# A change to a kernel

A Trainium2 kernel in Tile. Each change is traced through the code before it is run; then its result is given, and at the end why.

## The inputs

From the reference program:

~~~python
D_MODEL = 1024
BATCH = 1
SEQ = 256
DEPTH = 2
PLE_DIM = 256
D_FF = 2816
NORM_EPS = 1e-6
NEG_INF = -1e30
NUM_BUCKETS = 32
MAX_DISTANCE = 128
A_HEADS = 4
A_HEAD_DIM = 64
A_QBLOCK = 128
B_HEADS = 8
B_GROUPS = 2
B_REP = B_HEADS // B_GROUPS
B_HEAD_DIM = 64
B_CMP_LEN = 32
B_CMP_STRIDE = 16
B_CMP_HIDDEN = 256
B_SEL_BLOCK = 64
B_SEL_TOPK = 16
B_WINDOW = 512
B_QBLOCK = 64
B_SEL_FORCE = 1e6
C_HEADS = 8
C_GROUPS = 2
C_REP = C_HEADS // C_GROUPS
C_HEAD_DIM = 64
C_WINDOW = 128
C_QBLOCK = 128
A_WIDTH = A_HEADS * 2 * A_HEAD_DIM
B_WIDTH = B_HEADS * B_HEAD_DIM
B_KV = B_GROUPS * B_HEAD_DIM
C_WIDTH = C_HEADS * C_HEAD_DIM
C_KV = C_GROUPS * C_HEAD_DIM
N_BIAS_HEADS = A_HEADS + B_HEADS + C_HEADS
IN_SPLITS = (A_WIDTH, A_WIDTH, A_WIDTH,
             B_WIDTH, B_KV, B_KV, B_KV, B_KV, B_KV, B_KV, 3 * B_HEADS,
             C_WIDTH, C_KV, C_KV,
             D_MODEL, D_MODEL, D_MODEL)
kernel_name = "hybrid_diff_nsa_swa_macaron_trunk"
def setup_inputs(seed: int = 0) -> dict:
    key = jax.random.key(seed)
    ks = jax.random.split(key, 20)
    def nrm(k, shape, scale):
        return jax.random.normal(k, shape, jnp.float32) * scale
    return {
        'x': nrm(ks[0], (BATCH, SEQ, D_MODEL), 1.0),
        'p': nrm(ks[1], (DEPTH, BATCH, SEQ, PLE_DIM), 1.0),
        'norm_g': 1.0 + nrm(ks[2], (DEPTH, 4, D_MODEL), 0.05),
        'ffn1_wi': nrm(ks[3], (DEPTH, D_MODEL, 2 * D_FF), D_MODEL ** -0.5),
        'ffn1_wo': nrm(ks[4], (DEPTH, D_FF, D_MODEL), D_FF ** -0.5),
        'w_in': nrm(ks[5], (DEPTH, D_MODEL, D_IN), D_MODEL ** -0.5),
        'diff_lambda': nrm(ks[6], (DEPTH, 4, A_HEAD_DIM), 0.1),
        'diff_subln': 1.0 + nrm(ks[7], (DEPTH, 2 * A_HEAD_DIM), 0.05),
        'nsa_cmp_pos': nrm(ks[8], (DEPTH, 2, B_CMP_LEN, B_HEAD_DIM), 0.1),
        'nsa_cmp_w1': nrm(ks[9], (DEPTH, 2, B_CMP_LEN * B_HEAD_DIM, B_CMP_HIDDEN), (B_CMP_LEN * B_HEAD_DIM) ** -0.5),
        'nsa_cmp_w2': nrm(ks[10], (DEPTH, 2, B_CMP_HIDDEN, B_HEAD_DIM), B_CMP_HIDDEN ** -0.5),
        'swa_sinks': nrm(ks[11], (DEPTH, C_HEADS), 0.5),
        'w_branch': nrm(ks[12], (DEPTH, 3, A_WIDTH, D_MODEL), A_WIDTH ** -0.5),
        'w_out': nrm(ks[13], (DEPTH, D_MODEL, D_MODEL), D_MODEL ** -0.5),
        'ffn2_wi': nrm(ks[14], (DEPTH, D_MODEL, 2 * D_FF), D_MODEL ** -0.5),
        'ffn2_wo': nrm(ks[15], (DEPTH, D_FF, D_MODEL), D_FF ** -0.5),
        'w_ple': nrm(ks[16], (DEPTH, PLE_DIM, D_MODEL), PLE_DIM ** -0.5),
        'w_ple_gate': nrm(ks[17], (DEPTH, D_MODEL, D_MODEL), D_MODEL ** -0.5),
        'rel_bias': nrm(ks[18], (NUM_BUCKETS, N_BIAS_HEADS), 0.5),
        'final_norm': 1.0 + nrm(ks[19], (D_MODEL,), 0.05),
    }
def setup_inputs(seed=0):
    import zlib
    import numpy as np
    out = dict(_drawn_inputs(seed))
    spreads = {}
    factors = {'nsa_cmp_pos': 3.125, 'swa_sinks': 6.608}
    for name, (base, spread) in spreads.items():
        noise = np.random.default_rng([zlib.crc32(name.encode()), seed]).standard_normal(out[name].shape)
        drawn = base * np.exp(spread * noise) if base else spread * noise
        out[name] = jnp.asarray(drawn.astype(out[name].dtype))
    for name, factor in factors.items():
        out[name] = (out[name] * factor).astype(out[name].dtype)
    return out
~~~

## The kernel

This version passes the check below.

~~~python
import math
from contextlib import ExitStack
import numpy as np
import concourse.bass as bass
import concourse.tile as tile
from concourse import mybir
from concourse._compat import with_exitstack
F32 = mybir.dt.float32
F32R = mybir.dt.float32r
AF = mybir.ActivationFunctionType
ALU = mybir.AluOpType
AX = mybir.AxisListType
D, SEQ, DEPTH = 1024, 256, 2
PLE, DFF = 256, 2816
EPS = 1e-6
NEG = -1e30
NT = SEQ // 128
NK = D // 128
NF = DFF // 128
FG = DFF // 256
BUCKETS, MAXDIST = 32, 128
NB = 20
REV = 384
SUB = 1024
SKEW = 8
AHEAD = 2
RAWS = 4
WBUFS = 6
PACE_A, PACE_B, PACE_C = 0.75, 0.7, 0.6
def _head_order():
    a = [0, 1, 2, 3]
    b = [4 + 4 * g + 2 * pr + par for g in range(2) for par in range(2) for pr in range(2)]
    c = [12 + 4 * g + 2 * pr + par for g in range(2) for par in range(2) for pr in range(2)]
    return a + b + c
def _in_columns():
    sizes = [512, 512, 512, 512, 128, 128, 128, 128, 128, 128, 24, 512, 128, 128, 1024, 1024, 1024]
    names = "aq ak av bq bkc bvc bks bvs bkw bvw bg cq ck cv ga gb gc".split()
    at, pos = {}, 0
    for n, s in zip(names, sizes):
        at[n] = np.arange(pos, pos + s)
        pos += s
    gates = at["bg"].reshape(2, 2, 2, 3).transpose(3, 0, 2, 1).reshape(-1)
    cols = {
        "A0": np.concatenate([at["aq"][:256], at["ak"][:256]]),
        "A1": np.concatenate([at["aq"][256:], at["ak"][256:]]),
        "A2": at["av"],
        "Bk": np.concatenate([at["bkc"], at["bvc"], at["bks"], at["bkw"]]),
        "Bv": np.concatenate([at["bvs"], at["bvw"], gates]),
        "Bq": at["bq"],
        "Ck": np.concatenate([at["ck"], at["cv"]]),
        "Cq": at["cq"],
    }
    for b in "abc":
        for c in range(2):
            cols[f"g{b}{c}"] = at["g" + b][512 * c:512 * c + 512]
    return cols
def _subs(w, per):
    k, n = w.shape
    return w.reshape(k // (128 * per), per, 128, n).transpose(0, 2, 1, 3).reshape(-1, 128, per * n)
def _stream(i, x):
    cols = _in_columns()
    win = x["w_in"][i]
    def ffn(n, wi, wo):
        for f in range(FG):
            s = slice(256 * f, 256 * f + 256)
            yield f"{n}{f}", _subs(np.concatenate([wi[:, :DFF][:, s], wi[:, DFF:][:, s]], 1), 2)
        for c in range(2):
            yield f"{n}o{c}", _subs(wo[:, 512 * c:512 * c + 512], 2)
    def branch(b):
        for c in range(2):
            n = f"g{'abc'[b]}{c}"
            yield n, _subs(win[:, cols[n]], 2)
            yield f"br{b}{c}", _subs(x["w_branch"][i, b][:, 512 * c:512 * c + 512], 2)
    yield from ffn("f", x["ffn1_wi"][i], x["ffn1_wo"][i])
    for n in ("A0", "A1", "A2", "Ck", "Cq", "Bk", "Bq"):
        yield n, _subs(win[:, cols[n]], SUB // len(cols[n]))
    yield "w1", np.concatenate([_subs(x["nsa_cmp_w1"][i, kv], 4) for kv in range(2)], 0)
    yield from branch(0)
    yield from branch(2)
    yield from branch(1)
    for c in range(2):
        yield f"wo{c}", _subs(x["w_out"][i][:, 512 * c:512 * c + 512], 2)
    yield from ffn("F", x["ffn2_wi"][i], x["ffn2_wo"][i])
    for c in range(2):
        yield f"pp{c}", _subs(x["w_ple"][i][:, 512 * c:512 * c + 512], 2)
    for c in range(2):
        yield f"pg{c}", _subs(x["w_ple_gate"][i][:, 512 * c:512 * c + 512], 2)
def _layout(x):
    cols = _in_columns()
    xt = x["x"].reshape(NT, 128, NK, 128).transpose(0, 3, 2, 1).reshape(NT, 128, D)
    g = np.concatenate([x["norm_g"].reshape(DEPTH * 4, D), x["final_norm"].reshape(1, D)], 0)
    w2 = x["nsa_cmp_w2"].reshape(DEPTH, 2, 2, 128, 64).transpose(0, 3, 1, 2, 4)
    w2 = np.concatenate([w2[:, :, 0, :, None].repeat(2, 3).reshape(DEPTH, 128, 256),
                         w2[:, :, 1].reshape(DEPTH, 128, 128)], 2)
    pos = x["nsa_cmp_pos"].reshape(DEPTH, 2, 2, 8, 128).transpose(0, 4, 1, 2, 3).reshape(DEPTH, 128, 32)
    sinks = x["swa_sinks"].reshape(DEPTH, 2, 2, 2).transpose(0, 1, 3, 2).reshape(DEPTH, 8)
    return {
        "x": x["x"].reshape(SEQ, D),
        "xt": xt,
        "wbv": np.stack([x["w_in"][i][:, cols["Bv"]].reshape(NK, 128, 280).transpose(1, 0, 2).reshape(128, -1)
                         for i in range(DEPTH)]),
        "w2": w2,
        "pos": pos,
        "pT": x["p"].reshape(DEPTH, SEQ, 2, 128).transpose(0, 3, 2, 1).reshape(DEPTH, 128, 2 * SEQ),
        "ngt": g.reshape(-1, NK, 128).transpose(2, 0, 1).reshape(128, -1),
        "gfin": x["final_norm"].reshape(1, D),
        "lamp": x["diff_lambda"].reshape(DEPTH, 256),
        "subln": x["diff_subln"].T,
        "sinks": sinks,
        "relb": x["rel_bias"][:, _head_order()],
    }
def _constants():
    u = np.arange(REV)
    dist = 255 - u
    n = np.maximum(dist, 0)
    nf = np.maximum(n, 1).astype(np.float32)
    big = 16 + (np.log(nf / np.float32(16)) / np.float32(math.log(MAXDIST / 16)) * np.float32(16)).astype(np.int32)
    bucket = np.where(n < 16, n, np.minimum(big, BUCKETS - 1))
    onehot = (bucket[None, :] == np.arange(BUCKETS)[:, None]).astype(np.float32)
    dead = np.zeros((NB, REV), np.float32)
    dead[:, dist < 0] = NEG
    dead[12:, dist >= 128] = NEG
    ql, t, m = np.arange(128)[:, None, None], np.arange(2)[None, :, None], np.arange(16)[None, None, :]
    cmask = ((128 * t + ql - 16 * m - 31 >= 0) & (m < 15)).astype(np.float32).reshape(128, 32)
    return {"onehot": onehot, "dead": dead, "cmask": cmask, "ident": np.eye(128, dtype=np.float32),
            "fold": np.tile(np.eye(32, dtype=np.float32), (2, 1))}
class Flow:
    def __init__(self):
        self.side, self.pace, self.due = None, 0.0, 0.0
    def start(self, side, pace):
        self.side, self.pace, self.due = side, pace, 0.0
    def tick(self):
        if self.side is not None:
            self.due += self.pace
            while self.due >= 1.0:
                self.due -= 1.0
                if next(self.side, self) is self:
                    self.side = None
                    return
    def join(self):
        if self.side is not None:
            for _ in self.side:
                pass
            self.side = None
@with_exitstack
def trunk(ctx: ExitStack, tc: tile.TileContext, a: dict, out: bass.AP, index: list):
    nc = tc.nc
    PS = bass.MemoryType.PSUM
    flow = Flow()
    base = ctx.enter_context(tc.tile_pool(name="base", bufs=1))
    psum = ctx.enter_context(tc.tile_pool(name="psum", bufs=1, space=PS))
    dram = ctx.enter_context(tc.tile_pool(name="dram", bufs=1, space=bass.MemoryType.DRAM))
    def bank(tag, bufs, name):
        return psum.tile([128, 512], F32, tag=tag, bufs=bufs, name=name)
    def mm_bank(name):
        return bank("mm", 2, name)
    def tp_bank(name):
        return bank("tp", 3, name)
    def y_bank(name):
        return bank("y", 1, name)
    def blk(name):
        return base.tile([128, 2, NK, 128], F32R, tag="blk", bufs=6, name=name)
    def stage(name="stage"):
        return base.tile([128, 512], F32, tag="stage", bufs=4, name=name)
    def sub(o, x, y):
        nc.vector.tensor_tensor(o, x, y, op=ALU.subtract)
    def split(hi, lo, src, scale=None):
        if scale is None:
            nc.scalar.activation(hi, src, AF.Copy)
            sub(lo, src, hi.bitcast(F32))
        else:
            nc.scalar.activation(hi, src, AF.Copy, scale=scale)
            nc.vector.scalar_tensor_tensor(lo, src, scale, hi.bitcast(F32), op0=ALU.mult, op1=ALU.subtract)
    def mul3(ps, xh, xl, wh, wl, start, stop):
        nc.tensor.matmul(ps, xh, wh, start=start, stop=False)
        nc.tensor.matmul(ps, xh, wl, start=False, stop=False)
        nc.tensor.matmul(ps, xl, wh, start=False, stop=stop)
    def transposes(ps, srcs):
        w = srcs[0].shape[-1]
        for k, s in enumerate(srcs):
            p = s.shape[0]
            nc.tensor.transpose(ps[:w, k * p:(k + 1) * p], s, ident[:p, :p])
    queue = []
    class Weights:
        def __init__(self, width, pieces, per):
            self.width, self.per = width, per
            self.tiles = [None] * len(pieces)
            self.at = [len(queue) + j for j in range(len(pieces))]
            queue.extend((self, j, src, n) for j, (src, n) in enumerate(pieces))
        def __call__(self, k):
            j = k // self.per
            fetch(self.at[j] + AHEAD + 1)
            hi, lo = self.tiles[j]
            s = slice((k % self.per) * self.width, (k % self.per + 1) * self.width)
            return hi[:, s], lo[:, s]
    fetched = [0]
    def fetch(n):
        while fetched[0] < min(n, len(queue)):
            w, j, src, width = queue[fetched[0]]
            w.tiles[j] = load(src, width, 2 if fetched[0] < 4 else 1)
            fetched[0] += 1
    def load(src, n, parts=1):
        raw = base.tile([128, SUB], F32, tag="raw", bufs=RAWS, name="raw")
        hi = base.tile([128, SUB], F32R, tag="wh", bufs=WBUFS, name="wh")
        lo = base.tile([128, SUB], F32R, tag="wl", bufs=WBUFS, name="wl")
        for p in range(parts):
            s = slice(p * n // parts, (p + 1) * n // parts)
            nc.sync.dma_start(raw[:, s], src[:, s])
            split(hi[:, s], lo[:, s], raw[:, s])
        return hi, lo
    where, pos = {}, 0
    for i, n, c in index:
        where[i, n] = (pos, c)
        pos += c
    def streamed(i, name, width):
        p, c = where[i, name]
        return Weights(width, [(a["wst"][p + j], SUB) for j in range(c)], SUB // width)
    def product(lhs, nk, done, name, w, skew=SKEW):
        def run():
            ps = [None] * NT
            for step in range(nk + skew):
                for t, k in ((0, step), (1, step - skew)):
                    if 0 <= k < nk:
                        wh, wl = w(k)
                        if k == 0:
                            ps[t] = mm_bank(f"{name}{t}")
                        xh, xl = lhs(t, k)
                        mul3(ps[t][:, :w.width], xh, xl, wh, wl, k == 0, k == nk - 1)
                        if k == nk - 1:
                            done(t, ps[t])
                        flow.tick()
        return run
    class Norm:
        def __init__(self, row):
            self.row = row
            self.stat = [stats[:, row, t, :] for t in range(NT)]
            self.T = [None] * NT
        def turned(self, t, k, src):
            if self.T[t] is None:
                self.T[t] = blk("nT")
            T, n = self.T[t], src.shape[-1] // 128
            for m in range(n):
                nc.scalar.activation(T[:, 0, k + m, :], src[:, 128 * m:128 * m + 128], AF.Copy, scale=ngt[:, self.row, k + m:k + m + 1])
            for m in range(n):
                nc.vector.scalar_tensor_tensor(T[:, 1, k + m, :], src[:, 128 * m:128 * m + 128], ngt[:, self.row, k + m:k + m + 1],
                                               T[:, 0, k + m, :].bitcast(F32), op0=ALU.mult, op1=ALU.subtract)
        def turn(self, t, c):
            ps = tp_bank("nt")
            transposes(ps, [h[:, t, 512 * c + 128 * k:512 * c + 128 * k + 128] for k in range(4)])
            self.turned(t, 4 * c, ps)
        def square(self, t, c):
            sq = stage("sq")
            nc.scalar.activation(sq, h[:, t, 512 * c:512 * c + 512], AF.Square, accum_out=self.stat[t][:, c:c + 1])
        def finish(self, t):
            st = self.stat[t]
            nc.vector.tensor_scalar(st[:, 2:3], st[:, 0:1], 1.0 / D, EPS, op0=ALU.mult, op1=ALU.add)
            nc.vector.scalar_tensor_tensor(st[:, 2:3], st[:, 1:2], 1.0 / D, st[:, 2:3], op0=ALU.mult, op1=ALU.add)
            nc.gpsimd.tensor_tensor(st[:, 3:4], st[:, 2:3], mhalf[:, 0:1], op=ALU.pow)
            nc.vector.tensor_scalar(st[:, 4:5], st[:, 3:4], 0.5, None, op0=ALU.mult)
            nc.vector.tensor_scalar(st[:, 5:6], st[:, 3:4], 0.125, None, op0=ALU.mult)
        def r(self, t):
            return self.stat[t][:, 3:4]
        def half(self, t):
            return self.stat[t][:, 4:5]
        def eighth(self, t):
            return self.stat[t][:, 5:6]
        def lhs(self, t, k):
            return self.T[t][:, 0, k, :], self.T[t][:, 1, k, :]
    def residual(norm, c, scale, final=False):
        s = slice(512 * c, 512 * c + 512)
        def done(t, ps):
            nc.vector.scalar_tensor_tensor(h[:, t, s], ps, scale(t), h[:, t, s], op0=ALU.mult, op1=ALU.add)
            if not final:
                norm.turn(t, c)
            norm.square(t, c)
            if c == 1:
                norm.finish(t)
            if final:
                finish(t, c, norm.r(t))
        return done
    last = []
    def finish(t, c, r):
        if not last:
            last.append(base.tile([128, SUB], F32, tag="raw", bufs=RAWS, name="gfin"))
            nc.sync.dma_start(last[0], rows(a["gfin"], [[1, D]]))
            last.append(base.tile([128, NT, 512], F32, tag="blk", bufs=6, name="hg"))
        gfin, hg = last
        if c == 0:
            nc.vector.tensor_tensor(hg[:, t], h[:, t, :512], gfin[:, :512], op=ALU.mult)
        else:
            y = [stage("out") for _ in range(2)]
            nc.scalar.activation(y[0], hg[:, t], AF.Copy, scale=r)
            nc.vector.scalar_tensor_tensor(y[1], h[:, t, 512:], r, gfin[:, 512:], op0=ALU.mult, op1=ALU.mult)
            for k in range(2):
                nc.sync.dma_start(out[t * 128:(t + 1) * 128, 512 * k:512 * k + 512], y[k])
    def ffn(i, n, norm, after, aside=None):
        pool = None
        gT, held = [None] * NT, {}
        def begin():
            nonlocal pool
            pool = phase("ffn")
            for t in range(NT):
                gT[t] = pool.tile([128, 2, NF, 128], F32R, name=f"gT{t}")
        def gated(f):
            def done(t, ps):
                if f % 2 == 0:
                    held[t] = pool.tile([128, 2, 256], F32, tag="gated", bufs=4, name="gated")
                act = pool.tile([128, 256], F32, tag="act", bufs=3, name="act")
                nc.scalar.activation(act, ps[:, :256], AF.Silu, scale=norm.r(t))
                nc.vector.tensor_tensor(held[t][:, f % 2, :], act, ps[:, 256:], op=ALU.mult)
                if f % 2 or f == FG - 1:
                    first, m = f - f % 2, 2 * (f % 2 + 1)
                    ps = tp_bank("gt")
                    transposes(ps, [held[t][:, k // 2, (k % 2) * 128:(k % 2 + 1) * 128] for k in range(m)])
                    split(gT[t][:, 0, 2 * first:2 * first + m, :], gT[t][:, 1, 2 * first:2 * first + m, :],
                          ps[:, :m * 128].rearrange("p (k q) -> p k q", k=m))
            return done
        yield begin
        for f in range(FG):
            yield product(norm.lhs, NK, gated(f), "ff", streamed(i, f"{n}{f}", 512))
            if aside and f == 5:
                yield lambda: aside(pool)
        for c in range(2):
            yield product(lambda t, k: (gT[t][:, 0, k, :], gT[t][:, 1, k, :]), NF, after(c), "fo", streamed(i, f"{n}o{c}", 512))
    def attention(i, norm, after):
        pool = None
        merged = [None] * NT
        def begin():
            nonlocal pool
            pool = phase("attn")
            for t in range(NT):
                merged[t] = pool.tile([128, D], F32, name=f"merged{t}")
        def heads(name):
            return blk(name).rearrange("p x (k t) q -> p x k (t q)", k=4)
        def toT(dst, t, blocks, srcs):
            ps = tp_bank("qt")
            transposes(ps, srcs)
            v = ps[:, :len(srcs) * 128].rearrange("p (k q) -> p k q", q=128)
            ts = slice(t * 128, (t + 1) * 128)
            split(dst[:, 0, blocks, ts], dst[:, 1, blocks, ts], v)
        def scores(name, q, qb, t, key):
            ps = [psum.tile([128, 2, 256], F32, tag="s", bufs=2, name=name) for _ in range(2)]
            for m in range(2):
                for x, y in ((0, 0), (0, 1), (1, 0)):
                    for par in range(2):
                        r = slice(64 * par, 64 * par + 64)
                        kk = key(y, r, m)
                        o = ps[par][:, m, :math.prod(kk.shape[1:])]
                        if len(kk.shape) == 3:
                            o = o.rearrange("p (s n) -> p s n", s=kk.shape[1])
                        nc.tensor.matmul(o, q[r, x, qb[m], t * 128:(t + 1) * 128], kk, start=x + y == 0, stop=x == 1)
            return ps
        def softmax(p, ps, bias, sink=None):
            n = len(ps)
            st = pool.tile([128, 32], F32, tag="st", bufs=4, name="st")
            for j in range(n):
                low = 3.0e38 if sink is None else sink[:, j:j + 1]
                nc.vector.tensor_tensor_reduce(out=p[j], in0=ps[j], in1=bias[j], scale=-1.0, scalar=low,
                                               op0=ALU.add, op1=ALU.min, accum_out=st[:, j:j + 1])
                nc.scalar.activation(p[j], p[j], AF.Exp, bias=st[:, j:j + 1], scale=-1.0, accum_out=st[:, n + j:n + j + 1])
                if j % 2:
                    yield st
            yield st
        def turned(blocks):
            n = len(blocks)
            ps = tp_bank("pt")
            transposes(ps, blocks)
            T = pool.tile([128, 2, 4, 128], F32R, tag="pT", bufs=3, name="pT")
            split(T[:, 0, :n], T[:, 1, :n], ps[:, :n * 128].rearrange("p (j q) -> p j q", q=128))
            return T
        def pipelined(units, first, second):
            last = None
            for u in list(units) + [None]:
                if u is not None:
                    state = yield from first(u)
                if last is not None:
                    yield from second(*last)
                last = None if u is None else (u, state)
        def band(first):
            b = pool.tile([128, 4, 256], F32, tag="band", bufs=2, name="band")
            rev_band(b, first)
            return b
        def y_tile(name):
            return pool.tile([128, 2, 4, 128], F32R, tag="y", bufs=2, name=name)
        qk, va, yA = [None] * 2, [None], [None] * NT
        def done_a(m):
            def done(t, ps):
                if t == 0:
                    qk[m] = heads(f"qkA{m}")
                sb = stage()
                nc.scalar.activation(sb[:, :256], ps[:, :256], AF.Copy, scale=norm.eighth(t))
                nc.vector.tensor_scalar(sb[:, 256:], ps[:, 256:], norm.r(t), None, op0=ALU.mult)
                toT(qk[m], t, slice(0, 4), [sb[:, 128 * k:128 * k + 128] for k in range(4)])
            return done
        def done_av(t, ps):
            if t == 0:
                va[0] = blk("va").rearrange("p x (t k) e -> p x t (k e)", t=2)
            split(va[0][:, 0, t], va[0][:, 1, t], ps, norm.r(t))
        def attend_a():
            bnd = band(0)
            def first(u):
                m, t = u
                nk = 128 * (t + 1)
                s = scores("s", qk[m], [0, 1], t, lambda x, r, k: qk[m][r, x, 2 + k, :nk])
                yield
                p = pool.tile([128, 4, 256], F32, tag="p", bufs=3, name="p")
                st = None
                for st in softmax([p[:, j, :nk] for j in range(4)], [s[j // 2][:, j % 2, :nk] for j in range(4)],
                                  [bnd[:, 2 * m + j % 2, 256 - nk:] for j in range(4)]):
                    yield
                nc.vector.reciprocal(st[:, 8:12], st[:, 4:8])
                nc.vector.tensor_scalar(st[:, 10:12], st[:, 10:12], nlam[:, i:i + 1], None, op0=ALU.mult)
                for x in range(2):
                    nc.vector.tensor_scalar(p[:, 2 + x, :nk], p[:, 2 + x, :nk], st[:, 10 + x:11 + x], None, op0=ALU.mult)
                    nc.vector.scalar_tensor_tensor(p[:, x, :nk], p[:, x, :nk], st[:, 8 + x:9 + x], p[:, 2 + x, :nk],
                                                   op0=ALU.mult, op1=ALU.add)
                yield
                return p
            def second(u, p):
                m, t = u
                T = []
                for k in range(t + 1):
                    T.append(turned([p[:, x, k * 128:(k + 1) * 128] for x in range(2)]))
                    yield
                y_ps = y_bank("ya")[:, :256]
                for x in range(2):
                    o, hd = slice(x * 128, x * 128 + 128), slice((2 * m + x) * 128, (2 * m + x + 1) * 128)
                    for k in range(t + 1):
                        mul3(y_ps[:, o], T[k][:, 0, x, :], T[k][:, 1, x, :], va[0][:, 0, k, hd], va[0][:, 1, k, hd], k == 0, k == t)
                    yield
                y = pool.tile([128, 256], F32, tag="yt", bufs=2, name="yn")
                st = pool.tile([128, 32], F32, tag="st", bufs=4, name="st")
                for x in range(2):
                    o = slice(x * 128, x * 128 + 128)
                    nc.scalar.activation(y[:, o], y_ps[:, o], AF.Square, accum_out=st[:, x:x + 1])
                nc.vector.tensor_scalar(st[:, 2:4], st[:, 0:2], 1.0 / 128, EPS, op0=ALU.mult, op1=ALU.add)
                nc.gpsimd.tensor_tensor(st[:, 4:6], st[:, 2:4], mhalf[:, :2], op=ALU.pow)
                nc.vector.tensor_tensor(y.rearrange("p (h e) -> p h e", h=2), y_ps.rearrange("p (h e) -> p h e", h=2),
                                        st[:, 4:6, None].to_broadcast([128, 2, 128]), op=ALU.mult)
                yield
                if m == 0:
                    yA[t] = y_tile("yA")
                ps = tp_bank("yt")
                transposes(ps, [y[:, x * 128:x * 128 + 128] for x in range(2)])
                split(yA[t][:, 0, 2 * m:2 * m + 2], yA[t][:, 1, 2 * m:2 * m + 2],
                      ps[:, :256].rearrange("p (k q) -> p k q", k=2), sg[:, i:i + 1])
                yield
            yield from pipelined([(m, t) for m in range(2) for t in range(NT)], first, second)
        kB, qB, vB, half, sig = [None], [None], [None], [None], [None] * NT
        def done_bk(t, ps):
            if t == 0:
                kB[0] = heads("kB")
                half[0] = pool.tile([128, 4, 128], F32, tag="th", bufs=4, name="half")
            for c in range(2):
                sb = stage()
                src = ps[:, 256 * c:256 * c + 256].rearrange("p (x d) -> p x d", d=64)
                dst = sb.rearrange("p (x u d) -> p x u d", u=2, d=64)
                nc.scalar.activation(dst[:, :, 0, :], src, AF.Copy, scale=norm.r(t))
                nc.vector.tensor_scalar(dst[:, :, 1, :], src, norm.r(t), None, op0=ALU.mult)
                srcs = [sb[:, k * 128:(k + 1) * 128] for k in range(4)]
                if c == 0:
                    c_ps = tp_bank("ct")
                    transposes(c_ps, srcs)
                    v = c_ps.rearrange("p (x m u) -> p x m u", x=4, u=2)
                    for par in range(2):
                        r = slice(64 * par, 64 * par + 64)
                        nc.vector.tensor_copy(half[0][r, :, t * 64:(t + 1) * 64], v[r, :, :, par])
                else:
                    toT(kB[0], t, slice(0, 4), srcs)
        def values(v, ps, scale):
            o = v.rearrange("p g (x d) -> p g x d", x=2)
            split(o[:, :, 0], o[:, :, 1], ps.rearrange("p (g d) -> p g d", d=64), scale)
        def done_bv(t, ps):
            if t == 0:
                vB[0] = pool.tile([128, 2, NT, 2, 128], F32R, name="vB")
            for s in range(2):
                values(vB[0][:, s, t], ps[:, 128 * s:128 * s + 128], norm.r(t))
            sig[t] = pool.tile([128, 24], F32, name=f"sig{t}")
            nc.scalar.activation(sig[t], ps[:, 256:280], AF.Tanh, scale=norm.half(t))
            nc.vector.tensor_scalar(sig[t], sig[t], 0.5, 0.5, op0=ALU.mult, op1=ALU.add)
        def done_q(dst, name):
            def done(t, ps):
                if t == 0:
                    dst[0] = heads(name)
                sb = stage()
                nc.scalar.activation(sb, ps, AF.Copy, scale=norm.eighth(t))
                toT(dst[0], t, slice(0, 4), [sb[:, 128 * k:128 * k + 128] for k in range(4)])
            return done
        w1 = w2 = None
        kc, vc = [None], [None]
        def compress():
            pos = pool.tile([128, 2, 2, 8], F32, name="pos")
            nc.sync.dma_start(pos, a["pos"][i].rearrange("p (v s j) -> p v s j", v=2, s=2))
            e = pool.tile([128, 2, 2, 8, 32], F32, tag="p", bufs=3, name="e")
            nc.vector.memset(e[:, :, 1, :, 31:32], 0.0)
            for kv in range(2):
                for s in range(2):
                    nc.vector.tensor_tensor(
                        e[:, kv, s, :, 0:32 - s],
                        half[0][:, 2 * kv:2 * kv + 2, :].rearrange("p g (n j) -> p j (g n)", j=8)[:, :, s:],
                        pos[:, kv, s, :, None].to_broadcast([128, 8, 32 - s]), op=ALU.add)
            es = base.tile([128, 2, 2, 8, 2, 32], F32R, tag="blk", bufs=6, name="es")
            ev = es.rearrange("p a b c x n -> p (a b c) x n")
            split(ev[:, :, 0], ev[:, :, 1], e.rearrange("p a b c n -> p (a b c) n"))
            c_ps = mm_bank("cmp")
            for kv in range(2):
                for k in range(16):
                    both = es[:, kv, k // 8, k % 8].rearrange("p x n -> p (x n)")
                    wh, wl = w1(16 * kv + k)
                    o = c_ps[:64, kv * 256:(kv + 1) * 256]
                    nc.tensor.matmul(o, both, wh, start=k == 0, stop=False)
                    nc.tensor.matmul(o, both, wl, start=False, stop=k == 15)
                    flow.tick()
            c_sb = stage()
            nc.vector.tensor_copy(c_sb[:64], c_ps[:64])
            g_ps = tp_bank("gl")[:, :128]
            for k in range(4):
                nc.tensor.matmul(g_ps[:, 32 * k:32 * k + 32], c_sb[:64, 128 * k:128 * k + 128], fold, start=True, stop=True)
            gl = pool.tile([128, 128], F32, name="gl")
            nc.scalar.activation(gl, g_ps, AF.Square)
            nc.vector.tensor_scalar(gl, gl, 0.044715, 1.0, op0=ALU.mult, op1=ALU.add)
            nc.vector.tensor_tensor(gl, gl, g_ps, op=ALU.mult)
            nc.scalar.activation(gl, gl, AF.Tanh, scale=math.sqrt(2.0 / math.pi))
            nc.vector.tensor_scalar(gl, gl, 0.5, 0.5, op0=ALU.mult, op1=ALU.add)
            nc.vector.tensor_tensor(gl, gl, g_ps, op=ALU.mult)
            hid = pool.tile([128, 2, 128], F32R, name="hid")
            split(hid[:, 0], hid[:, 1], gl)
            w2h, w2l = w2(0)
            k_ps = tp_bank("kc")
            for f in range(2):
                s, n = slice(128 * f, 128 * f + 128), slice(32 * f, 32 * f + 32)
                mul3(k_ps[:, :32], w2h[:, s], w2l[:, s], hid[:, 0, n], hid[:, 1, n], f == 0, f == 1)
            kbd = pool.tile([128, 2, 32], F32, name="kbd")
            nc.gpsimd.memset(kbd, 0.0)
            kv_ = k_ps[:, :32].rearrange("p (g n) -> p g n", g=2)
            nc.vector.tensor_copy(kbd[0:64, :, 0:16], kv_[0:64])
            nc.vector.tensor_copy(kbd[64:128, :, 16:32], kv_[64:128])
            kt = pool.tile([128, 2, 2, 32], F32R, name="kc")
            split(kt[:, 0], kt[:, 1], kbd)
            v_ps = tp_bank("vc")
            for g in range(2):
                for f in range(2):
                    s, n = slice(256 + 64 * f, 320 + 64 * f), slice(64 + 32 * f + 16 * g, 80 + 32 * f + 16 * g)
                    mul3(v_ps[:16, 64 * g:64 * g + 64], hid[:, 0, n], hid[:, 1, n], w2h[:, s], w2l[:, s], f == 0, f == 1)
            vc[0] = pool.tile([16, 2, 128], F32R, name="vc")
            values(vc[0], v_ps[:16, :128], None)
            kc[0] = kt
        def weighted(y_ps, v, T, start, stop):
            nc.tensor.matmul(y_ps, v, T[:, 0], start=start, stop=False)
            nc.tensor.matmul(y_ps, v, T[:, 1], start=False, stop=stop)
        def gather(y, y_ps, g):
            tmp = pool.tile([128, 256], F32, tag="yt", bufs=2, name="yt")
            nc.scalar.activation(tmp[0:64], y_ps[64:128, 0:256], AF.Copy)
            nc.scalar.activation(tmp[64:128], y_ps[0:64, 256:512], AF.Copy)
            for par in range(2):
                r = slice(64 * par, 64 * par + 64)
                nc.vector.tensor_tensor(tmp[r], tmp[r], y_ps[r, 256 * par:256 * par + 256], op=ALU.add)
            v = tmp.rearrange("p (m q) -> p m q", m=2)
            split(y[:, 0, 2 * g:2 * g + 2, :], y[:, 1, 2 * g:2 * g + 2, :], v)
        yB, pcT = [None] * NT, {}
        def attend_cmp(t):
            s_ps = tp_bank("sc")
            for j in range(4):
                mul3(s_ps[:, 32 * j:32 * j + 32], qB[0][:, 0, j, t * 128:(t + 1) * 128], qB[0][:, 1, j, t * 128:(t + 1) * 128],
                     kc[0][:, 0, j // 2], kc[0][:, 1, j // 2], True, True)
            yield
            p = pool.tile([128, 8, 16], F32, tag="pc", bufs=2, name="pc")
            st = pool.tile([128, 32], F32, tag="st", bufs=4, name="st")
            nc.vector.tensor_tensor(p, s_ps[:, :128].rearrange("p (h n) -> p h n", h=8), cbias[:, t], op=ALU.add)
            nc.vector.tensor_reduce(st[:, 0:8], p, axis=AX.X, op=ALU.max)
            nc.vector.tensor_tensor(p, p, st[:, 0:8, None].to_broadcast([128, 8, 16]), op=ALU.subtract)
            nc.scalar.activation(p, p, AF.Exp)
            yield
            nc.vector.tensor_reduce(st[:, 8:16], p, axis=AX.X, op=ALU.add)
            nc.vector.reciprocal(st[:, 8:16], st[:, 8:16])
            nc.vector.tensor_tensor(st[:, 0:8].rearrange("p (g a b) -> p g a b", g=2, a=2),
                                    st[:, 8:16].rearrange("p (g a b) -> p g a b", g=2, a=2),
                                    sig[t][:, 0:8].rearrange("p (g b a) -> p g a b", g=2, a=2), op=ALU.mult)
            nc.vector.tensor_tensor(p, p, st[:, 0:8, None].to_broadcast([128, 8, 16]), op=ALU.mult)
            nc.vector.tensor_tensor(p, p, cmask[:, None, t, :].to_broadcast([128, 8, 16]), op=ALU.mult)
            yield
            for g in range(2):
                ps = tp_bank("pct")
                for par in range(2):
                    for m in range(2):
                        j = 2 * par + m
                        nc.tensor.transpose(ps[:16, 128 * j:128 * j + 128], p[:, 4 * g + 2 * m + par, :], ident)
                T = pool.tile([16, 2, 512], F32R, tag="pcT", bufs=2, name="pcT")
                split(T[:, 0], T[:, 1], ps[:16])
                pcT[t, g] = T
                yield
        def attend_b():
            bnd, y_ps = {}, {}
            def first(u):
                g, t, ss = u
                if g not in bnd:
                    bnd[g] = band(4 + 4 * g)
                if t == 0:
                    p = pool.tile([128, 4, 2, 128], F32, tag="p", bufs=3, name="p")
                    s = scores("s", qB[0], [2 * g, 2 * g + 1], 0, lambda x, r, m: kB[0][r, x, g:g + 3:2, :128])
                    rows = [(j, k) for j in range(4) for k in range(2)]
                    pr = [p[:, j, k] for j, k in rows]
                    sr = [s[j // 2].rearrange("p m (k n) -> p m k n", k=2)[:, j % 2, k] for j, k in rows]
                    br = [bnd[g][:, j, 128:] for j, k in rows]
                else:
                    p = pool.tile([128, 4, 256], F32, tag="p", bufs=3, name="p")
                    s = scores("s", qB[0], [2 * g, 2 * g + 1], 1, lambda x, r, m: kB[0][r, x, 2 * ss[0] + g, :])
                    pr = [p[:, j] for j in range(4)]
                    sr = [s[j // 2][:, j % 2] for j in range(4)]
                    br = [bnd[g][:, j] for j in range(4)]
                n = len(pr)
                yield
                st = None
                for st in softmax(pr, sr, br):
                    yield
                nc.vector.reciprocal(st[:, 2 * n:3 * n], st[:, n:2 * n])
                for k, x in enumerate(ss):
                    o = st[:, 2 * n + k:3 * n:len(ss)]
                    nc.vector.tensor_tensor(o, o, sig[t][:, 8 + 8 * x + 4 * g:12 + 8 * x + 4 * g], op=ALU.mult)
                for j in range(n):
                    nc.vector.tensor_scalar(pr[j], pr[j], st[:, 2 * n + j:2 * n + j + 1], None, op0=ALU.mult)
                yield
                return p
            def second(u, p):
                g, t, ss = u
                if yB[t] is None:
                    while kc[0] is None:
                        yield
                    yB[t] = y_tile("yB")
                    yield from attend_cmp(t)
                if ss[0] == 0:
                    y_ps[g, t] = y_bank("yb")
                for x in ss:
                    for k in range(t + 1):
                        T = turned([p[:, j, x, :] if t == 0 else p[:, j, 128 * k:128 * k + 128] for j in range(4)])
                        yield
                        weighted(y_ps[g, t], vB[0][:, x, k, g], T.rearrange("p x j q -> p x (j q)"), x == 0 and k == 0, False)
                        yield
                if ss[-1] == 1:
                    weighted(y_ps[g, t], vc[0][:, g], pcT[t, g], False, True)
                    gather(yB[t], y_ps[g, t], g)
                    yield
            yield from pipelined([(g, t, ss) for t, sets in ((0, [(0, 1)]), (1, [(0,), (1,)])) for g in range(2) for ss in sets], first, second)
        kC, qC, vC, yC = [None], [None], [None], [None] * NT
        def done_ck(t, ps):
            if t == 0:
                kC[0] = heads("kC")
                vC[0] = pool.tile([128, NT, 2, 128], F32R, name="vC")
            sb = stage()
            src = ps[:, :128].rearrange("p (x d) -> p x d", d=64)
            dst = sb[:, :256].rearrange("p (x u d) -> p x u d", u=2, d=64)
            nc.scalar.activation(dst[:, :, 0, :], src, AF.Copy, scale=norm.r(t))
            nc.vector.tensor_scalar(dst[:, :, 1, :], src, norm.r(t), None, op0=ALU.mult)
            toT(kC[0], t, slice(0, 2), [sb[:, 0:128], sb[:, 128:256]])
            values(vC[0][:, t], ps[:, 128:256], norm.r(t))
        def attend_c():
            bnd = {}
            for t in range(NT):
                yC[t] = y_tile("yC")
            def first(u):
                g, t = u
                nk = 128 * (t + 1)
                if g not in bnd:
                    bnd[g] = band(12 + 4 * g)
                s = scores("s", qC[0], [2 * g, 2 * g + 1], t, lambda x, r, m: kC[0][r, x, g, :nk])
                yield
                p = pool.tile([128, 4, 256], F32, tag="p", bufs=3, name="p")
                sink = nsink[:, i, 4 * g:4 * g + 4]
                pr = [p[:, j, :nk] for j in range(4)]
                st = None
                for st in softmax(pr, [s[j // 2][:, j % 2, :nk] for j in range(4)], [bnd[g][:, j, 256 - nk:] for j in range(4)], sink):
                    yield
                sub(st[:, 8:12], st[:, 0:4], sink)
                nc.scalar.activation(st[:, 8:12], st[:, 8:12], AF.Exp)
                nc.vector.tensor_tensor(st[:, 8:12], st[:, 8:12], st[:, 4:8], op=ALU.add)
                nc.vector.reciprocal(st[:, 12:16], st[:, 8:12])
                for j in range(4):
                    nc.scalar.activation(pr[j], pr[j], AF.Copy, scale=st[:, 12 + j:13 + j])
                yield
                return p
            def second(u, p):
                g, t = u
                y_ps = y_bank("yc")
                for k in range(t + 1):
                    T = turned([p[:, j, 128 * k:128 * k + 128] for j in range(4)])
                    yield
                    weighted(y_ps, vC[0][:, k, g], T.rearrange("p x j q -> p x (j q)"), k == 0, k == t)
                    yield
                gather(yC[t], y_ps, g)
                yield
            yield from pipelined([(g, t) for g in range(2) for t in range(NT)], first, second)
        def branch(b, yT, last=False):
            def parts(c):
                th = [None] * NT
                s = slice(512 * c, 512 * c + 512)
                def gate(t, ps):
                    th[t] = pool.tile([128, 512], F32, tag="th", bufs=4, name="th")
                    nc.scalar.activation(th[t], ps, AF.Tanh, scale=norm.half(t))
                def mix(t, ps):
                    if b == 0:
                        nc.vector.scalar_tensor_tensor(merged[t][:, s], th[t], 1.0, ps, op0=ALU.add, op1=ALU.mult)
                    else:
                        nc.vector.scalar_tensor_tensor(th[t], th[t], 1.0, ps, op0=ALU.add, op1=ALU.mult)
                        nc.vector.tensor_tensor(merged[t][:, s], merged[t][:, s], th[t], op=ALU.add)
                    if last:
                        if c == 0:
                            mT[t] = blk("mT")
                        ps = tp_bank("mt")
                        transposes(ps, [merged[t][:, 512 * c + 128 * k:512 * c + 128 * k + 128] for k in range(4)])
                        split(mT[t][:, 0, 4 * c:4 * c + 4, :], mT[t][:, 1, 4 * c:4 * c + 4, :],
                              ps.rearrange("p (k q) -> p k q", k=4), 0.5)
                return gate, mix
            def gated(c, done):
                return product(norm.lhs, NK, done, "gate", streamed(i, f"g{'abc'[b]}{c}", 512))
            def mixed(c, done):
                return product(lambda t, k: (yT[t][:, 0, k, :], yT[t][:, 1, k, :]), 4, done, "br", streamed(i, f"br{b}{c}", 512), 4)
            both = [parts(c) for c in range(2)]
            if last:
                for c in range(2):
                    yield gated(c, both[c][0])
                yield flow.join
                for c in range(2):
                    yield mixed(c, both[c][1])
            else:
                for c in range(2):
                    yield gated(c, both[c][0])
                    yield mixed(c, both[c][1])
        mT = [None] * NT
        def project(name, done, width=512):
            return product(norm.lhs, NK, done, name, streamed(i, name, width))
        yield begin
        yield project("A0", done_a(0))
        yield project("A1", done_a(1))
        yield project("A2", done_av)
        yield lambda: flow.start(attend_a(), PACE_A)
        yield project("Ck", done_ck, 256)
        yield project("Cq", done_q(qC, "qC"))
        yield project("Bk", done_bk)
        yield flow.join
        yield lambda: flow.start(attend_c(), PACE_C)
        wbv = a["wbv"][i]
        yield product(norm.lhs, NK, done_bv, "Bv",
                      Weights(280, [(wbv[:, k * 280:(k + n) * 280], n * 280) for k, n in ((0, 3), (3, 3), (6, 2))], 3))
        yield project("Bq", done_q(qB, "qB"))
        yield from branch(0, yA)
        yield flow.join
        yield lambda: flow.start(attend_b(), PACE_B)
        w1 = streamed(i, "w1", 256)
        w2 = Weights(384, [(a["w2"][i], 384)], 1)
        yield compress
        yield from branch(2, yC)
        yield from branch(1, yB, True)
        for c in range(2):
            yield product(lambda t, k: (mT[t][:, 0, k, :], mT[t][:, 1, k, :]), NK, after(c), "wo", streamed(i, f"wo{c}", 512))
    def ple(i, norm, after):
        pT = pp = None
        def begin():
            nonlocal pT, pp
            raw = base.tile([128, SUB], F32, tag="raw", bufs=RAWS, name="praw")
            nc.sync.dma_start(raw[:, :2 * SEQ], a["pT"][i])
            pT = base.tile([128, 2, 2, SEQ], F32R, tag="blk", bufs=6, name="pT")
            split(pT[:, 0], pT[:, 1], raw[:, :2 * SEQ].rearrange("p (k q) -> p k q", k=2))
            pp = base.tile([128, NT, D], F32, tag="blk", bufs=6, name="pp")
        def plain(s):
            return lambda t, ps: nc.scalar.activation(pp[:, t, s], ps, AF.Copy)
        def gate(s, add):
            def done(t, ps):
                th = stage("th")
                nc.scalar.activation(th, ps, AF.Tanh, scale=norm.half(t))
                nc.vector.scalar_tensor_tensor(th, th, 1.0, pp[:, t, s], op0=ALU.add, op1=ALU.mult)
                add(t, th)
            return done
        yield begin
        for c in range(2):
            yield product(lambda t, k: (pT[:, 0, k, t * 128:(t + 1) * 128], pT[:, 1, k, t * 128:(t + 1) * 128]), 2,
                          plain(slice(512 * c, 512 * c + 512)), "pp", streamed(i, f"pp{c}", 512), 2)
        for c in range(2):
            yield product(norm.lhs, NK, gate(slice(512 * c, 512 * c + 512), after(c)), "pg", streamed(i, f"pg{c}", 512))
    ngt = base.tile([128, 4 * DEPTH + 1, NK], F32, name="ngt")
    nc.sync.dma_start(ngt, a["ngt"].rearrange("p (n k) -> p n k", k=NK))
    stats = base.tile([128, 4 * DEPTH + 1, NT, 8], F32, name="stats")
    h = base.tile([128, NT, D], F32, name="h")
    ident = base.tile([128, 128], F32, name="ident")
    mhalf = base.tile([128, 4], F32, name="mhalf")
    fold = base.tile([64, 32], F32, name="fold")
    cmask = base.tile([128, 2, 16], F32, name="cmask")
    nsink = base.tile([128, DEPTH, 8], F32, name="nsink")
    nlam = base.tile([128, DEPTH], F32, name="nlam")
    sg = base.tile([128, DEPTH], F32, name="sg")
    cbias = base.tile([128, NT, 8, 16], F32, name="cbias")
    table = dram.tile([1, NB * REV], F32, name="table")
    rev = dram.tile([128, NB * REV], F32, name="rev")
    def rows(src, steps):
        return bass.AP(tensor=src.tensor, offset=src.offset, ap=[[0, 128]] + steps)
    def rev_band(b, first, queue=nc.sync):
        ap = rev[:, :]
        queue.dma_start(b, bass.AP(tensor=ap.tensor, offset=ap.offset + first * REV + 127,
                                   ap=[[NB * REV - 1, 128], [REV, 4], [1, 256]]))
    def setup(pool):
        onehot = pool.tile([32, REV], F32, name="onehot")
        nc.sync.dma_start(onehot, a["onehot"])
        dead = pool.tile([NB, REV], F32, name="dead")
        nc.sync.dma_start(dead, a["dead"])
        relb = pool.tile([32, NB], F32, name="relb")
        nc.sync.dma_start(relb, a["relb"])
        tb_ps = tp_bank("tb")
        nc.tensor.matmul(tb_ps[:NB, :REV], relb, onehot, start=True, stop=True)
        tb = pool.tile([NB, REV], F32, name="tb")
        nc.vector.tensor_tensor(tb, tb_ps[:NB, :REV], dead, op=ALU.add)
        nc.gpsimd.dma_start(table[0, :].rearrange("(n u) -> n u", n=NB), tb)
        nc.gpsimd.dma_start(rev, table.to_broadcast([128, NB * REV]))
        nc.gpsimd.memset(cbias, NEG)
        for g in range(2):
            b = pool.tile([128, 4, 256], F32, tag="band", bufs=1, name="band")
            rev_band(b, 4 + 4 * g, nc.gpsimd)
            b = b.rearrange("p (par pr) c -> p par pr c", par=2)
            for par in range(2):
                o = cbias.rearrange("p t (g pr par) n -> p t g par pr n", g=2, par=2)
                nc.vector.tensor_copy(o[:, 0, g, par, :, 0:7], b[:, par, :, 159:256:16])
                nc.vector.tensor_copy(o[:, 1, g, par, :, 0:15], b[:, par, :, 31:256:16])
        nc.sync.dma_start(cmask, a["cmask"].rearrange("p (t n) -> p t n", t=2))
        nc.sync.dma_start(fold, a["fold"])
        nc.sync.dma_start(nsink, rows(a["sinks"], [[8, DEPTH], [1, 8]]))
        nc.vector.tensor_scalar(nsink, nsink, -1.0, None, op0=ALU.mult)
        subln = pool.tile([128, DEPTH], F32, name="subln")
        nc.sync.dma_start(subln, a["subln"])
        lamp = pool.tile([128, DEPTH, 256], F32, name="lamp")
        nc.sync.dma_start(lamp, rows(a["lamp"], [[256, DEPTH], [1, 256]]))
        lv = lamp.rearrange("p l (a b d) -> p (l a) b d", a=2, b=2)
        lam = pool.tile([128, 8], F32, name="lam")
        lprod = pool.tile([128, 4, 64], F32, name="lprod")
        nc.vector.tensor_tensor(lprod, lv[:, :, 0, :], lv[:, :, 1, :], op=ALU.mult)
        nc.vector.tensor_reduce(lam[:, 0:4], lprod, axis=AX.X, op=ALU.add)
        nc.scalar.activation(lam[:, 4:8], lam[:, 0:4], AF.Exp)
        for i in range(DEPTH):
            init = 0.8 - 0.6 * math.exp(-0.3 * i)
            sub(nlam[:, i:i + 1], lam[:, 5 + 2 * i:6 + 2 * i], lam[:, 4 + 2 * i:5 + 2 * i])
            nc.vector.tensor_scalar(nlam[:, i:i + 1], nlam[:, i:i + 1], -init, None, op0=ALU.add)
            nc.vector.tensor_scalar(sg[:, i:i + 1], subln[:, i:i + 1], 1.0 - init, None, op0=ALU.mult)
    opened = []
    def phase(name):
        while opened:
            opened.pop().close()
        stack = ExitStack()
        opened.append(stack)
        return stack.enter_context(tc.tile_pool(name=name, bufs=1, reuse_waits="tile"))
    norms = [Norm(n) for n in range(4 * DEPTH + 1)]
    work = []
    for i in range(DEPTH):
        n = norms[4 * i:4 * i + 5]
        work += ffn(i, "f", n[0], lambda c, n=n: residual(n[1], c, n[0].half), setup if i == 0 else None)
        work += attention(i, n[1], lambda c, n=n: residual(n[2], c, lambda t: 1.0))
        work += ffn(i, "F", n[2], lambda c, n=n: residual(n[3], c, n[2].half))
        work += ple(i, n[3], lambda c, n=n, i=i: residual(n[4], c, lambda t: 0.5, i == DEPTH - 1))
    nc.vector.memset(mhalf, -0.5)
    nc.scalar.activation(nlam, mhalf[:, :DEPTH], AF.Silu)
    xt = base.tile([128, NT, D], F32, tag="blk", bufs=6, name="xt")
    for t in range(NT):
        for k in range(0, NK, 4):
            nc.sync.dma_start(xt[:, t, 128 * k:128 * k + 512], a["xt"][t][:, 128 * k:128 * k + 512])
            for m in range(k, k + 4, 2):
                norms[0].turned(t, m, xt[:, t, 128 * m:128 * m + 256])
            if t == 0:
                fetch(k // 4 + 1)
        fetch(4)
    for t in range(NT):
        nc.sync.dma_start(h[:, t, :], a["x"][t * 128:(t + 1) * 128, :])
        for c in range(2):
            norms[0].square(t, c)
        norms[0].finish(t)
    nc.sync.dma_start(ident, a["ident"])
    for step in work:
        step()
    while opened:
        opened.pop().close()
def kernel(**inputs):
    import concourse.bacc as bacc
    from concourse.bass_utils import run_bass_kernel_spmd
    x = {k: np.asarray(v) for k, v in inputs.items()}
    stream = [(i, n, s) for i in range(DEPTH) for n, s in _stream(i, x)]
    index = [(i, n, len(s)) for i, n, s in stream]
    host = {**_layout(x), "wst": np.concatenate([s for _, _, s in stream], 0), **_constants()}
    host = {n: np.ascontiguousarray(v) for n, v in host.items()}
    nc = bacc.Bacc("TRN2", target_bir_lowering=False, num_devices=1)
    arrays, aps = {}, {}
    for n, v in host.items():
        arrays[f"in_{n}"] = v
        aps[n] = nc.dram_tensor(f"in_{n}", v.shape, mybir.dt.from_np(v.dtype), kind="ExternalInput").ap()
    y = nc.dram_tensor("out_y", (SEQ, D), F32, kind="ExternalOutput").ap()
    with tile.TileContext(nc, schedule_with_timeline_sim=True) as tc:
        trunk(tc, aps, y, index)
    r = run_bass_kernel_spmd(nc, [arrays], core_ids=[0])
    return r.results[0]["out_y"].reshape(1, SEQ, D)
~~~

## The check

Each version is built for the chip and then run in the instruction-level simulator with its race detector on. The run must end, and the outputs must be finite and agree with the reference within bounds. A version can fail by a data race, a semaphore race, a deadlock, NaN or inf, wrong values, a read of memory that it has not written, or a refusal by the build. The simulator fills memory that was never written with NaN and refuses most reads of bytes that still belong to an earlier tile. Tile gives a tile its slot at its first write; tiles of one tag take their slots in the order in which the code first writes them, while other ready work may be reordered; a deadlock over slots is found when the kernel is built.

## Change 1, to the kernel above

~~~diff
--- before.py
+++ after.py
@@ -310,8 +310,18 @@
                 nc.vector.tensor_tensor(held[t][:, f % 2, :], act, ps[:, 256:], op=ALU.mult)
                 if f % 2 or f == FG - 1:
                     first, m = f - f % 2, 2 * (f % 2 + 1)
-                    ps = tp_bank("gt")
-                    transposes(ps, [held[t][:, k // 2, (k % 2) * 128:(k % 2 + 1) * 128] for k in range(m)])
+                    U16 = mybir.dt.bfloat16
+                    I16 = mybir.dt.uint16
+                    hv = held[t].rearrange("p a b -> p (a b)").bitcast(I16).rearrange("p (n two) -> p n two", two=2)
+                    tt = pool.tile([128, 512], F32, tag="tt", bufs=1, name="tt")
+                    pl = pool.tile([128, 2, 4, 128], U16, tag="pl", bufs=2, name="pl")
+                    pm = pool.tile([128, 2, 512], U16, tag="pm", bufs=1, name="pm")
+                    tv = tt.bitcast(I16).rearrange("p (n two) -> p n two", two=2)
+                    for w in range(2):
+                        nc.vector.tensor_copy(pm[:, w, :128*m].bitcast(I16), hv[:, :128*m, w])
+                        nc.sync.dma_start(pl[:, w, :m], pm[:, w, :128 * m], transpose=True)
+                        nc.vector.tensor_copy(tv[:, :128*m, w], pl[:, w, :m].rearrange("p a b -> p (a b)").bitcast(I16))
+                    ps = tt
                     split(gT[t][:, 0, 2 * first:2 * first + m, :], gT[t][:, 1, 2 * first:2 * first + m, :],
                           ps[:, :m * 128].rearrange("p (k q) -> p k q", k=m))
             return done
~~~

### Trace

1. The diff has one hunk, inside `gated(f).done`.
- It removes `ps = tp_bank("gt")` (PSUM tag `tp`) and the `m` TensorE transposes of `held[t]`.
- It adds `hv`, a uint16 view of `held[t]`, shape [128, 512, 2].
- It adds three SBUF tiles in the ffn pool: `tt` F32 [128,512] bufs 1, `pl` bf16 [128,2,4,128] bufs 2, `pm` bf16 [128,2,512] bufs 1.
- For w = 0, 1 it adds a VectorE copy `hv` → `pm`, an SP DMA transpose `pm` → `pl`, and a VectorE copy `pl` → `tv`, the uint16 view of `tt`.
- `split` now reads `ps = tt`.

2. Trip counts. FG = 2816 // 256 = 11.
- The block runs at f = 1, 3, 5, 7, 9 with m = 4 and first = 0, 2, 4, 6, 8.
- It also runs at f = 10 with m = 2 and first = 10.
- The `gT` blocks written are 0:4 at f = 1, 8:12 at f = 5 and 20:22 at f = 10, so NF = 22 is covered as before.

3. Does the ffn pool still fit? Bytes per partition, small tiles rounded up to 32.
- Base, large tags: blk 49152, stage 8192, raw 16384, wh 24576, wl 24576, sum 122880.
- Base, small tiles: ngt 288, stats 576, h 8192, ident 512, mhalf 32, fold 128, cmask 128, nsink 64, nlam 32, sg 32, cbias 1024, sum 11008. Base is 133888.
- ffn of layer 0: gT 45056, gated 8192, act 3072, sum 56320.
- `setup(pool)`: 1536 + 1536 + 96 + 1536 + 4096 + 32 + 2048 + 32 + 1024 = 11936.
- New: tt 2048, pl 2 × 2048, pm 2048, sum 8192.
- ffn pool 76448; with base 210336, against about 208 KiB = 212992. The margin is about 2,500 bytes.
- Cross-check with the attention pool over the same base: merged 8192, st 512, pT 12288, band 8192, y 8192, p 12288, yt 2048, th 8192, vB 4096, pcT 8192, vC 2048, small tiles 4672, sum 78912. That is larger than 76448, so the peak does not move. Space holds.

4. Is any unwritten byte read? At f = 10 a fresh `held[t]` has only `held[t][:, 0, :]` written, floats 0..255.
- `hv[:, :128*m, w]` with m = 2 reads n = 0..255, exactly those.
- `pm[:, w, :256]` is written and then read by the DMA; `pl[:, w, :2]` is written by the DMA and read by the second copy.
- `tv[:, :256, w]` over both w fills `tt[:, :256]`, and `split` reads `ps[:, :m * 128]`, 256 columns.
- At m = 4, both halves of `held[t]` were written at f − 1 and f. Every read has its writer under the same name.

5. Slots and ordering.
- `pm` with one slot is first written by a VectorE copy that needs both DMAs of the previous block finished. Those depend on earlier VectorE copies.
- `tt` with one slot needs the previous `split` finished, both the ScalarE `hi` and the VectorE `sub`, which stand earlier in the code.
- `pl` alternates between two slots.
- The SP queue also carries the `raw` loads. A load waiting for a `raw` slot depends on splits written earlier than itself, so likely no cycle forms.
- The removed block took one `tp` bank and the TensorE wait on `held[t]`. The release of `held[t]` now follows the VectorE reads, which are tracked on the same tile.
- All transposing DMAs come from `nc.sync`. The Trainium skill, "DMA: Bandwidth & Descriptors", counts those issued from SP as one stream and names corruption only between two streams. No race is found here.

6. Are the VectorE copies legal and exact? Both sides are uint16 in SBUF, with step 2 on one side, at 2-byte-aligned starts. The Trainium skill, "VectorE: DVE Perf Modes", states that integer operands go through fp32 and are exact below 2^24; 65535 is below that. Input and output are different tiles, so no overlap arises. The bits survive both copies.

7. Is the DMA transpose legal? It is issued from SP, the destination is SBUF, the dtype is bf16 on both sides, and the partition count 128 is a multiple of 16. The offsets of `pl[:, w]` are 0 and 1024 bytes, 32-byte aligned. The source is 2-D [128, 128m] and the destination 3-D [128, m, 128]. The code needs `pl[j, w, k, p] = pm[p, w, 128k + j]`. Whether the builder takes this pair of shapes and maps it in that order, the Trainium skill does not say, so the point stays open.

8. What values does the DMA carry? The two copies use `.bitcast(I16)`, but `nc.sync.dma_start(pl[:, w, :m], pm[:, w, :128 * m], transpose=True)` names both tiles at their declared dtype, and `U16 = mybir.dt.bfloat16`.
- `hv[..., 0]` and `hv[..., 1]` are the two 16-bit halves of each float. One of them, w = 0 in little-endian order, is the low 16 mantissa bits of `act * ps[:, 256:]`.
- These are products of fp32 values from random inputs, so those bits are close to uniform.
- Read as bf16, bits 14..7 are the exponent. All eight are set with probability 1/256, which is NaN, or inf when the low seven bits are zero.
- The first block (layer 0, f = 1, t = 0, m = 4) moves 128 × 512 = 65536 such elements. About 256 are non-finite, nearly all NaN.
- The chance of none is (255/256)^65536, effectively zero.
- The high half holds sign, exponent and seven mantissa bits of a finite float, so that plane is finite.
- So a float-typed operand full of NaN is read from `pm` and written to `pl` on the first trip, on every schedule.

9. Would the final output still be right? If the DMA moved those bytes untouched and in the order of step 7, the second copy would reassemble each float in `tt` and `gT` would equal the earlier result bit for bit. The NaN then exists only on the way, in the bf16 operands of the DMA; no uint16 view covers that instruction.

10. Weighing. Space, unwritten reads, slots and races close in steps 3 to 6. A refusal or a different block order for the 2-D to 3-D transpose is possible, but no printed line shows it. The non-finite bf16 content of `pm[:, 0, :512]` is certain and is met at the first DMA transpose, before any output comparison. The check counts NaN on the way as a failure. The version passes only if the simulator lets a transposing DMA carry NaN patterns unexamined. The forecast is a failure by NaN at that first transpose, with a pass second and a build refusal third.

Verdict before the run: it produces NaN or inf (chance of passing: 35 in 100).

### Result

The version produced NaN or inf.

~~~text
NonfiniteError: pm_304 has 264 nan elements, 0.40283203125%
~~~

## Trying a fix

Step 8 found this fault: `pm_304` is `pm`, and 264 NaN of 128 × 512 = 65536 elements is the reported 0.40283203125%, near the 256 non-finite expected. The transpose must carry raw halves under an integer type, so both `pm` and `pl` need uint16.

~~~diff
--- before.py
+++ after.py
@@ -311,5 +311,5 @@
                 if f % 2 or f == FG - 1:
                     first, m = f - f % 2, 2 * (f % 2 + 1)
-                    U16 = mybir.dt.bfloat16
+                    U16 = mybir.dt.uint16
                     I16 = mybir.dt.uint16
                     hv = held[t].rearrange("p a b -> p (a b)").bitcast(I16).rearrange("p (n two) -> p n two", two=2)
~~~

Both operands of the DMA become uint16, which has no NaN pattern, while their sizes, offsets and slots stay the same; the existing bitcasts of `pm` and `pl` become neutral. The element is still two bytes, but the builder may accept only bf16 or fp16 for a transpose. The block order from [128, 128m] to [128, m, 128] is also still unproved and could give wrong values. A pass is more likely than either. Chance of passing: 72 in 100.

The patched version passed the check.

The pass confirms that the build takes uint16 for this transpose and that the simulator's output is then within bounds; the patched version was not run on a chip. The patch relabels `pm` and `pl`: the same bytes move in the same order, so only the check is quieted. It gives up no overlap and no part of the change. "Must carry raw halves under an integer type" holds for this check; no run shows the bf16 label altering a bit.

## Why change 1 failed

The deciding rule is read from the message and the pass together: the simulator refuses NaN in the float-typed source of a `dma_start`, even one that is only moved. Before the change, TensorE read `held[t]` as whole finite fp32 values, so no half stood under a float type of its own.

Likely only the checker objects. The Trainium skill, "DMA: Bandwidth & Descriptors", ties a cast to differing dtypes and allows no compute with a transpose. That page lists only bf16 and fp16 for the transpose on its ucode-transpose path, while the build and simulator took uint16; the pass settles nothing about the chip there.

The trace in hindsight. Step 8 decided it, and it holds: it saw that the DMA names `pm` at bf16, and its estimate agrees with the message.

Step 8 assumed little-endian order and near-uniform low bits; the count supports uniform bits but does not name w or the block. Step 10 guessed that the simulator examines the operand; the message and the pass bear it out. Step 7 left the 2-D to 3-D shapes open: this version built, and the patched version keeps those shapes and passes, so in the simulator the block order is the one needed, as step 9 supposed. No second fault showed behind the first.

To carry over. When fp32 data is split into 16-bit halves for a DMA transpose, check the dtype under which every instruction names the staging tiles, the DMA included. Low halves typed as bf16 are NaN about once in 258 elements, and the simulator stops on them.
